# A change to a kernel

A Trainium2 kernel in raw Bass for eight cores. Each change is traced through the code before it is run; then its result is given, and at the end why.

## The inputs

From the reference program:

~~~python
D_MODEL = 1024
BATCH = 8
SEQ = 4096
DEPTH = 1
CHUNK = 64
Q_BLOCK = 128
N_MEM = 256
HEAD_DIM = 64
A_HEADS = 4
A_QK_DIM = HEAD_DIM
A_V_DIM = 2 * HEAD_DIM
B_HEADS = 8
B_DIM = HEAD_DIM
B_LEFT_CHUNKS = 8
B_BAND = B_LEFT_CHUNKS + 1
REL_CLIP = 128
C_HEADS = 4
C_DIM = 128
D_FF = 2816
ROPE_THETA = 10000.0
EPS = 1e-6
NEG = -1e30
N_BRANCH = 3
A_Q = A_HEADS * 2 * A_QK_DIM
A_V = A_HEADS * A_V_DIM
B_W = B_HEADS * B_DIM
C_W = C_HEADS * C_DIM
BRANCH_W = 512
IN_COLS = 2 * A_Q + A_V + 3 * B_W + C_W
def setup_inputs(seed: int = 0) -> dict:
    key = jax.random.key(seed)
    ks = iter(jax.random.split(key, 40))
    L, D, F = DEPTH, D_MODEL, D_FF
    def w(shape, fan_in):
        return jax.random.normal(next(ks), shape, jnp.float32) * (fan_in ** -0.5)
    def gain(shape):
        return 1.0 + 0.01 * jax.random.normal(next(ks), shape, jnp.float32)
    def small(shape, s):
        return s * jax.random.normal(next(ks), shape, jnp.float32)
    return {
        "x": jax.random.normal(next(ks), (BATCH, SEQ, D), jnp.float32),
        "mem": jax.random.normal(next(ks), (BATCH, N_MEM, D), jnp.float32),
        "ffn1_norm": gain((L, D)),
        "ffn1_wg": w((L, D, F), D),
        "ffn1_wu": w((L, D, F), D),
        "ffn1_wd": w((L, F, D), F),
        "mix_norm": gain((L, D)),
        "w_in": w((L, D, IN_COLS), D),
        "a_q_norm": gain((L, A_QK_DIM)),
        "a_k_norm": gain((L, A_QK_DIM)),
        "a_lambda": small((L, 4, A_QK_DIM), 0.1),
        "a_sub_norm": gain((L, A_V_DIM)),
        "b_q_norm": gain((L, B_DIM)),
        "b_k_norm": gain((L, B_DIM)),
        "b_rel_bias": small((L, B_HEADS, 2 * REL_CLIP + 1), 0.1),
        "mem_norm": gain((L, D)),
        "w_mem_kv": w((L, D, 2 * C_W), D),
        "c_q_norm": gain((L, C_DIM)),
        "c_k_norm": gain((L, C_DIM)),
        "w_gate": w((L, D, N_BRANCH * D), D),
        "b_gate": small((L, N_BRANCH * D), 0.01),
        "w_branch": w((L, N_BRANCH, BRANCH_W, D), BRANCH_W),
        "w_out": w((L, D, D), D),
        "ffn2_norm": gain((L, D)),
        "ffn2_wg": w((L, D, F), D),
        "ffn2_wu": w((L, D, F), D),
        "ffn2_wd": w((L, F, D), F),
        "final_norm": gain((L, D)),
    }
~~~

## The kernel

This version passes the check below. Parts that the changes do not touch are left out, as marked.

~~~python
import math
from contextlib import ExitStack
import numpy as np
import concourse.bass as bass
import concourse.mybir as mybir
from concourse.bass_utils import run_bass_kernel_spmd
F32 = mybir.dt.float32
BF16 = mybir.dt.bfloat16
AF = mybir.ActivationFunctionType
ALU = mybir.AluOpType
AX = mybir.AxisListType.X
D = 1024
SEQ = 4096
NMEM = 256
DFF = 2816
NFC = DFF // 128
T = 512
EPS = 1e-6
NSLOT = 4
SLOTW = 4096
LA = 6
LAMBDA_INIT = 0.8 - 0.6 * math.exp(-0.3 * 0)
PV_FFN1, PV_MIX, PV_FFN2, PV_FIN, PV_MEMN = 0, 8, 16, 24, 32
# ... lines 24 to 30 left out
CM_INV1024, CM_BD64, CM_C128, CM_ONES, CM_IDENT, CM_ROT, CM_MASKA, CM_ONESL, CM_ONESR, CM_SEL0, CM_SEL1 = range(11)
NCM = 11
NEG = -30000.0
SM_NEGLAM, SM_GSUB, SM_EPS, SM_ONE = 0, 1, 2, 8
CSCALE = 128.0 ** -0.5
# ... lines 36 to 60 left out
    for nm, w in units:
# ... lines 62 to 64 left out
UNITS, UOFF, WALLW = build_units()
# ... lines 66 to 97 left out
    wall = np.empty((128, WALLW), np.float32)
    for nm, w in UNITS:
# ... lines 100 to 128 left out
    cm = np.zeros((128, NCM, 128), np.float32)
# ... lines 130 to 149 left out
    pos = np.arange(S, dtype=np.float32)
# ... lines 151 to 159 left out
    bt = rel[:, idx]
    return np.ascontiguousarray(bt.transpose(1, 0, 2)).astype(np.float32)
class Dry:
    def then_inc(self, sem, value=1):
        return self
    def wait_ge(self, sem, value):
        return self
    def matmul(self, *a, **k):
        return self
    def activation(self, *a, **k):
        return self
    def copy(self, *a, **k):
        return self
    def mul(self, *a, **k):
        return self
    def tensor_tensor(self, *a, **k):
        return self
    def scalar_tensor_tensor(self, *a, **k):
        return self
# ... lines 179 to 188 left out
    def dma_start(self, *a, **k):
        return self
# ... lines 191 to 194 left out
    def wait_ge(self, name, sem, value):
        if value > self.seen.get(name, 0):
            self.seen[name] = value
            self.e.wait_ge(sem, value)
# ... lines 199 to 214 left out
    def sig(self, name, *key):
        n = self.count[name] = self.count.get(name, 0) + 1
        assert self.dry or self.value[(name, *key)] == n
        self.value[(name, *key)] = n
        return self._sem(name), 1
    def dsig(self, name, *key):
        n = self.count[name] = self.count.get(name, 0) + 16
        assert self.dry or self.value[(name, *key)] == n
        self.value[(name, *key)] = n
        return self._sem(name), 16
    def at(self, name, *key):
        return name, self._sem(name), (self.value.get((name, *key), 1) if self.dry else self.value[(name, *key)])
    def vacant(self, key, bank):
        b, n = self.need[bank]
        self.bank[key] = (bank, self.tenants[bank])
        self.tenants[bank] += 1
        self.need[bank] = (bank, self.tenants[bank])
        return f"free{b}", self._sem(f"free{b}"), n
# ... lines 233 to 237 left out
    def filled(self, key):
        return self.sig(f"full{self.bank[key][0]}", key)
    def full(self, key):
        return self.at(f"full{self.bank[key][0]}", key)
    def release(self, key):
        return self._sem(f"free{self.bank[key][0]}"), 1
    def released(self, key):
        b, n = self.bank.get(key, (0, 0))
        return f"free{b}", self._sem(f"free{b}"), n + 1
# ... lines 247 to 253 left out
    def take(self):
        b = self.banks[self.n % len(self.banks)]
        self.n += 1
        return b
JOBS = [(nm, i) for nm in ("ak", "av", "aq", "bk", "bv", "bq", "cq") for i in range(4)]
ROPED = ("ak", "aq")
TOKEN_MAJOR = ("av", "bv")
FM = [i for i, (nm, _) in enumerate(JOBS) if nm not in TOKEN_MAJOR]
RP = [i for i, (nm, _) in enumerate(JOBS) if nm in ROPED]
JOB = {j: i for i, j in enumerate(JOBS)}
JOB_CM = {"ak": CM_BD64, "aq": CM_BD64, "bk": CM_BD64, "bq": CM_BD64, "cq": CM_C128}
JOB_PV = {"ak": PV_AK, "aq": PV_AQ, "bk": PV_BK, "bq": PV_BQ, "cq": PV_CQ}
def build_program(S=SEQ, debug=False):
    NT = S // T
# ... lines 268 to 270 left out
    memT = nc.dram_tensor("memT", [D, NMEM], F32, kind="ExternalInput").ap()
    wall = nc.dram_tensor("wall", [128, WALLW], F32, kind="ExternalInput").ap()
    pvec_d = nc.dram_tensor("pvec", [128, NPV], F32, kind="ExternalInput").ap()
    cmat_d = nc.dram_tensor("cmat", [128, NCM * 128], F32, kind="ExternalInput").ap()
    cos_d = nc.dram_tensor("cosT", [128, S], F32, kind="ExternalInput").ap()
    sin_d = nc.dram_tensor("sinT", [128, S], F32, kind="ExternalInput").ap()
    btab_d = nc.dram_tensor("btab", [128, 8, 640], F32, kind="ExternalInput").ap()
    outT = nc.dram_tensor("outT", [D, S], F32, kind="ExternalOutput").ap()
    scr = nc.dram_tensor("scr", [128, WALLW], BF16, kind="Internal").ap()
# ... lines 280 to 286 left out
    x_sb = sb("x_sb", [128, 8, T], F32)
    hT = sb("hT", [128, 8, T], BF16)
    U = sb("U", [128, 24, T], BF16)
    wring = sb("wring", [128, NSLOT, SLOTW], BF16)
    cos_sb = sb("cos_sb", [128, T], F32)
    sin_sb = sb("sin_sb", [128, T], F32)
    BT = sb("BT", [128, 8, 640], BF16)
    mkT = sb("mkT", [128, 4, NMEM], BF16)
    mvc = sb("mvc", [128, 2, 4, AVW], BF16)
    cm = sb("cm", [128, NCM, 128], BF16)
# ... lines 297 to 304 left out
    psall = es.enter_context(nc.psum_tensor("psall", [128, 8, 512], F32))
    ps = [psall[:, i, :] for i in range(8)]
    def hid(fc):
        return U[:, fc, :]
    def C(i, m=128):
        return cm[:, i, 0:m]
# ... lines 311 to 321 left out
    ERING, BLAG = 7, 3
# ... lines 323 to 328 left out
    def a_weighted(t):
        nkb = 4 * t + 4
        plan, done = [], 0
# ... lines 332 to 343 left out
        plan[-1] += range(done, 4 * nkb)
        return plan
    Uf = U[:, 8:24, :].bitcast(F32).rearrange("p (k a) c -> p k (a c)", a=2)
    xflat = x_sb[:, :, :].rearrange("p a b -> p (a b)")
# ... lines 348 to 358 left out
    def gain(col):
        return pv[:, col:col + 1]
# ... lines 361 to 364 left out
    def job_dst(t, nm, i):
        if nm == "ak":
            return akT[:, i, t * T:(t + 1) * T]
        if nm == "aq":
            return aqT(i)
        if nm == "bk":
            return bkT[:, i, (t % 2) * T:(t % 2) * T + T]
        if nm == "bq":
            return bqT(i)
        if nm == "cq":
            return cqT(i)
        if nm == "av":
            return avc[:, t * 4 + i, :, 0:128]
        return bvc[:, (t * 4 + i) % 8, :, 0:64]
    per_tile = [f"ffn1_up{i}" for i in range(11)] + [f"ffn1_dn{dc}" for dc in range(8)]
    per_tile += ["in_ak", "in_av", "in_aq", "in_bk", "in_bv", "in_bq", "in_cq"]
    for dc in range(8):
        per_tile.append(f"gate{dc}")
        if dc % 2 == 0:
# ... lines 384 to 393 stand in the diff
    NORM_GAIN = (PV_FFN1, PV_MIX, PV_FFN2, PV_FIN)
    def b_blocks(t):
        return list(range(max(0, 4 * t - 4), 4 * t + 4))
    def b_cols(t, j):
# ... lines 398 to 400 left out
        return [(cc, j) for cc in range(4) for j in b_blocks(t)]
    def bank_of(key):
        return ps[V.bank[key][0]]
    def tick(tails):
# ... lines 405 to 418 stand in the diff
        def stat_mm(t, n, kc, square, bank=7):
            key = ("st", t, n)
            if kc == 0:
                q.wait_ge(*vacant(key, bank))
            mm = e.matmul(ps[bank][:, :], C(CM_INV1024), square, start=(kc == 0), stop=(kc == 7), skip_group_check=True)
            if kc == 7:
# ... lines 425 to 446 stand in the diff
                q.wait_ge(*vacant(key, b := nb.take()))
                q.wait_ge(*at("mksq", h))
                e.matmul(ps[b][:, 0:NMEM], C(CM_C128), sqh[:, h % 2, 0:NMEM], start=True, stop=True).then_inc(*filled(key))
            unit_end[i] = ("mk", 3)
            i = unit("mv")
            for mb in range(2):
# ... lines 453 to 459 stand in the diff
        def ffn(t, f):
            nb = Rotation(range(7))
            n_in, n_out = (0, 1) if f == 1 else (2, 3)
            for fc in range(NFC):
                if fc % 2 == 0:
                    i = unit(f"ffn{f}_up{fc // 2}")
                for part in range(2):
                    key = ("gu"[part], t, f, fc)
                    q.wait_ge(*vacant(key, b := nb.take()))
                    for kc in range(8):
                        q.wait_ge(*at("h", t, n_in, kc))
                        mm = e.matmul(ps[b][:, :], Wv(i, ((2 * (fc % 2) + part) * 8 + kc) * 128, 128), hT[:, kc, :],
                                      start=(kc == 0), stop=(kc == 7))
                    mm.then_inc(*filled(key))
                unit_end[i] = key
                if f == 1 and fc == 0 and t > 0:
                    q.wait_ge(*at("xsq", t - 1, 3, 7))
                    stat_mm(t - 1, 3, 7, U[:, 23, :])
            nb.over(range(6))
            for dc in range(8):
                i = unit(f"ffn{f}_dn{dc}")
                key = ("dn", t, f, dc)
                q.wait_ge(*vacant(key, b := nb.take()))
                for fc in range(NFC):
                    q.wait_ge(*released(("u", t, f, fc)))
                    mm = e.matmul(ps[b][:, :], Wv(i, fc * 128, 128), hid(fc), start=(fc == 0), stop=(fc == NFC - 1))
                mm.then_inc(*filled(key))
                unit_end[i] = key
                if dc >= 1:
                    q.wait_ge(*at("xsq", t, n_out, dc - 1))
                    stat_mm(t, n_out, dc - 1, U[:, 22 + (dc - 1) % 2, :])
                if f == 2 and t + 1 < NT and dc in (0, 2):
# ... lines 492 to 494 left out
            if f == 1 or t + 1 == NT:
                q.wait_ge(*at("xsq", t, n_out, 7))
                stat_mm(t, n_out, 7, U[:, 23, :])
# ... lines 498 to 503 stand in the diff
                    if ci == 0:
                        slot[nm] = unit(f"in_{nm}")
                    i = slot[nm]
                    key = ("pj", t, step)
                    q.wait_ge(*vacant(key, b := nb.take()))
                    for kc in range(8):
                        q.wait_ge(*at("h", t, 1, kc))
                        if nm in TOKEN_MAJOR:
                            mm = e.matmul(ps[b][:, :], hT[:, kc, ci * 128:(ci + 1) * 128], Wv(i, kc * 512, 512),
                                          start=(kc == 0), stop=(kc == 7))
                        else:
                            mm = e.matmul(ps[b][:, :], Wv(i, (ci * 8 + kc) * 128, 128), hT[:, kc, :],
                                          start=(kc == 0), stop=(kc == 7))
                    mm.then_inc(*filled(key))
                    unit_end[i] = key
                if step - 1 in FM:
                    key = ("hs", t, step - 1)
                    q.wait_ge(*vacant(key, b := nb.take()))
                    q.wait_ge(*at("hsq", t, step - 1))
                    e.matmul(ps[b][:, :], C(JOB_CM[JOBS[step - 1][0]]), sqh[:, FM.index(step - 1) % 2, :],
                             start=True, stop=True).then_inc(*filled(key))
                if step - 2 in RP:
                    key = ("rt", t, step - 2)
                    q.wait_ge(*vacant(key, b := nb.take()))
                    q.wait_ge(*released(("pj", t, step - 2)))
                    e.matmul(ps[b][:, :], C(CM_ROT), qn[:, RP.index(step - 2) % 2, :],
                             start=True, stop=True).then_inc(*filled(key))
        def a_tail(t, h, nb):
# ... lines 532 to 534 left out
            q.wait_ge(*vacant(key, b := nb.take()))
            q.wait_ge(*at("onorm", t, h))
            for qb in range(4):
                mm = e.matmul(ps[b][:, qb * 128:qb * 128 + 128], onorm[:, qb, :], C(CM_IDENT), start=(qb == 0),
                              stop=(qb == 3), skip_group_check=True)
            mm.then_inc(*filled(key))
            yield
        def attention_a(t, tails, nb):
# ... lines 543 to 545 left out
            def weighted(n):
# ... lines 547 to 554 left out
                for comp in range(2):
                    E = a_exp(n, comp)
                    q.wait_ge(*released(("aS", t, h, j, comp)))
                    for qb in range(qb0, 4):
                        g = 4 * comp + qb
                        mm = e.matmul(ps[g // 3][:, (g % 3) * 129:(g % 3) * 129 + 129], E[:, qb * 128:qb * 128 + 128],
# ... lines 561 to 564 left out
            for n, (h, j) in enumerate(order):
# ... lines 566 to 573 left out
                for comp in range(2):
                    rows = slice(comp * 64, comp * 64 + 64)
                    mm = e.matmul(ps[bs[comp]][:, c0:T], akT[rows, h, j * 128:(j + 1) * 128], aqT(h)[rows, c0:T],
                                  start=True, stop=not diag, skip_group_check=True)
                    if diag:
                        mm = e.matmul(ps[bs[comp]][:, c0:c0 + 128], C(CM_IDENT), C(CM_MASKA), start=False,
# ... lines 580 to 602 left out
        def attention_b(t, tails):
# ... lines 604 to 622 left out
            for n, (cc, j) in enumerate(order):
# ... lines 624 to 629 left out
                for half in range(2):
                    rows = slice(half * 64, half * 64 + 64)
                    mm = e.matmul(ps[b + half][:, 0:c1 - c0], bkT[rows, cc, (j % 8) * 128:(j % 8 + 1) * 128],
# ... lines 633 to 647 left out
        def attention_c(t, tails):
            nb = Rotation((4, 5, 6, 7))
            q.wait_ge(*at("mones"))
            q.wait_ge(*released(("mv", 1)))
            for step in range(6):
# ... lines 653 to 664 left out
                if 1 <= step < 5:
# ... lines 666 to 669 left out
                    for mb in range(2):
                        q.wait_ge(*released(("cS", t, h, mb)))
                        for qb in range(4):
                            mm = e.matmul(ps[bo + qb // 2][:, (qb % 2) * 129:(qb % 2) * 129 + 129],
# ... lines 674 to 676 left out
                if step >= 2:
                    h = step - 2
                    turn(("ctr", t, h), (h % 2) * 2, qn[:, h % 2, :], released(("cO", t, h)))
        def gates(t):
            nb = Rotation(range(7))
            for dc in range(8):
# ... lines 683 to 685 left out
                for n in range(3):
                    key = ("pg", t, dc, n)
                    q.wait_ge(*vacant(key, b := nb.take()))
                    for kc in range(8):
                        mm = e.matmul(ps[b][:, :], Wv(i, (n * 8 + kc) * 128, 128), hT[:, kc, :],
                                      start=(kc == 0), stop=(kc == 7))
                    mm.then_inc(*filled(key))
                unit_end[i] = key
                for n in range(3):
                    key = ("pb", t, dc, n)
                    q.wait_ge(*vacant(key, b := nb.take()))
                    for kc in range(4):
                        if n == 0:
                            q.wait_ge(*released(("otr", t, kc)))
                        else:
                            q.wait_ge(*released((("btr", "ctr")[n - 1], t, kc)))
                        mm = e.matmul(ps[b][:, :], Wv(ib, (((dc % 2) * 3 + n) * 4 + kc) * 128, 128), oT(n, kc),
                                      start=(kc == 0), stop=(kc == 3))
                    mm.then_inc(*filled(key))
                unit_end[ib] = key
            for dc in range(8):
# ... lines 707 to 709 left out
                q.wait_ge(*vacant(key, b := nb.take()))
                for kc in range(8):
                    q.wait_ge(*at("y", t, kc))
                    mm = e.matmul(ps[b][:, :], Wv(i, ((dc % 4) * 8 + kc) * 128, 128), yT(kc),
                                  start=(kc == 0), stop=(kc == 7))
                mm.then_inc(*filled(key))
                unit_end[i] = key
                if dc >= 1:
                    q.wait_ge(*at("xsq", t, 2, dc - 1))
# ... lines 719 to 725 stand in the diff
                    q.wait_ge(*at("x0sq" + "ad"[kc % 2], t, kc))
# ... lines 727 to 732 stand in the diff
            attention_c(t, tails)
            gates(t)
            ffn(t, 2)
    def act_program(e):
        q = Waits(e)
# ... lines 738 to 761 stand in the diff
                e.activation(out=sqh[:, h % 2, 0:NMEM], in_=bank_of(key)[:, 0:NMEM], func=AF.Square,
                             scale=1.0).then_inc(*sig("mksq", h))
                q.wait_ge(*full(("mkst", h)))
                if h >= 2:
                    q.wait_ge(*released(("mk", h - 2)))
                rstd(ftmp[:, h % 2, 0:NMEM], bank_of(("mkst", h))[:, 0:NMEM], ("mkst", h), "mkr", h)
            for mb in range(2):
                q.wait_ge(*full(("mv", mb)))
                e.copy(out=mvc[:, mb, :, 0:128],
                       in_=bank_of(("mv", mb))[:, :].rearrange("p (a c) -> p a c", c=128)).then_inc(*release(("mv", mb)))
        def x_square(t, n, dc, key):
            q.wait_ge(*released(key))
            if dc >= 2:
                q.wait_ge(*at("statmm", t, n, dc - 2))
            e.activation(out=U[:, 22 + dc % 2, :], in_=x_sb[:, dc, :], func=AF.Square,
                         scale=1.0).then_inc(*sig("xsq", t, n, dc))
        def norm(t, n):
            key = ("st", t, n)
            q.wait_ge(*full(key))
            if n == 0 and t > 0:
                q.wait_ge(*at("h", t - 1, 2, 7))
            elif n == 3 and t + 1 < NT:
                q.wait_ge(*at("h", t + 1, 0, 7))
            elif n == 1 and t > 0:
                q.wait_ge(*at("h", t - 1, 3, 7))
            elif n > 0:
                q.wait_ge(*at("h", t, n - 1, 7))
            rstd(rn, bank_of(key)[:, :], key, "r", t, n)
        def next_square(t, kc):
# ... lines 791 to 793 left out
            e.activation(out=xnext_sq(kc), in_=xnext(kc), func=AF.Square, scale=1.0).then_inc(*sig("nsq", t, kc))
        def ffn(t, f):
            for fc in range(NFC):
                sg = ftmp[:, fc % 3, :]
                if fc >= 3:
                    q.wait_ge(*released(("u", t, f, fc - 3)))
                elif f == 1 and t > 0:
# ... lines 801 to 803 left out
                q.wait_ge(*full(("g", t, f, fc)))
                e.activation(out=sg, in_=bank_of(("g", t, f, fc))[:, :], func=AF.Exp,
                             scale=-1.0).then_inc(*sig("sig1", t, f, fc))
                q.wait_ge(*at("sig1", t, f, fc))
                e.activation(out=sg, in_=sg, func=AF.Ln, bias=one_ap, scale=1.0).then_inc(*sig("sig2", t, f, fc))
                q.wait_ge(*at("sig2", t, f, fc))
                e.activation(out=sg, in_=sg, func=AF.Exp, scale=-1.0).then_inc(*sig("sig3", t, f, fc))
            n = 1 if f == 1 else 3
            if f == 2 and t + 1 < NT:
                for kc in range(4):
                    next_square(t + 1, kc)
            for dc in range(8):
                x_square(t, n, dc, ("dn", t, f, dc))
                if f == 2 and t + 1 < NT:
                    if dc == 1:
                        for kc in range(4, 8):
                            next_square(t + 1, kc)
                    if dc == 2:
                        norm(t + 1, 0)
            if f == 1 or t + 1 == NT:
# ... lines 824 to 832 stand in the diff
                               in_=bank_of(key)[:, :].rearrange("p (a c) -> p a c", c=128)).then_inc(*release(key))
                    elif nm == "bv":
                        e.copy(out=job_dst(t, nm, ci),
                               in_=bank_of(key)[:, :].rearrange("p (a c) -> p a c", c=64)).then_inc(*release(key))
                    else:
                        m = FM.index(step)
                        if m >= 2:
                            q.wait_ge(*full(("hs", t, FM[m - 2])))
                        e.activation(out=sqh[:, m % 2, :], in_=bank_of(key)[:, :], func=AF.Square,
                                     scale=1.0).then_inc(*sig("hsq", t, step))
                if step - 1 in FM:
                    m = FM.index(step - 1)
                    q.wait_ge(*full(("hs", t, step - 1)))
                    if m >= 2:
                        q.wait_ge(*released(("pj", t, FM[m - 2])))
                    rstd(ftmp[:, m % 2, :], bank_of(("hs", t, step - 1))[:, :], ("hs", t, step - 1), "hr", t, step - 1)
        def a_tail(t, h):
# ... lines 850 to 852 left out
            e.activation(out=asm[:, 12:16], in_=asm[:, 8:12], func=AF.Ln, bias=eps_ap,
                         scale=1.0 / 128).then_inc(*sig("oln", t, h))
            q.wait_ge(*at("oln", t, h))
            e.activation(out=asm[:, 12:16], in_=asm[:, 12:16], func=AF.Exp, scale=-0.5).then_inc(*sig("or", t, h))
            yield
        def attention_a(t, tails):
            nkb = 4 * t + 4
            for h in range(4):
                for j in range(nkb):
                    c0 = max(j - 4 * t, 0) * 128
                    if h * nkb + j >= ERING:
                        ph, pj = divmod(h * nkb + j - ERING, nkb)
                        q.wait_ge(*at("apv", t, ph, pj))
                    for comp in range(2):
                        key = ("aS", t, h, j, comp)
                        q.wait_ge(*full(key))
                        e.activation(out=a_exp(h * nkb + j, comp)[:, c0:T], in_=bank_of(key)[:, c0:T],
                                     func=AF.Exp, scale=0.125).then_inc(*release(key))
# ... lines 871 to 876 left out
        def attention_b(t, tails):
            order = b_order(t)
            for n, (cc, j) in enumerate(order):
# ... lines 880 to 883 left out
                q.wait_ge(*full(("bS", t, cc, j)))
                b = V.bank[key][0]
                e.activation(out=b_exp(n)[:, :, 0:c1 - c0], in_=psall[:, b:b + 2, 0:c1 - c0], func=AF.Exp,
                             scale=0.125).then_inc(*release(key))
                tick(tails)
                tick(tails)
                if cc == 0 and j == order[-1][1]:
                    while tails:
                        tick(tails)
        def attention_c(t):
            for h in range(4):
                for mb in range(2):
                    key = ("cS", t, h, mb)
                    if h == 3:
                        q.wait_ge(*at("cpv", t, 0, mb))
                    q.wait_ge(*full(key))
                    e.activation(out=etmp[:, (2 * h + mb) % 6, :], in_=bank_of(key)[:, :], func=AF.Exp,
                                 scale=CSCALE).then_inc(*release(key))
        def gates(t):
            for dc in range(8):
                for n in range(3):
                    key = ("pg", t, dc, n)
                    gf = ftmp[:, n, :]
                    q.wait_ge(*full(key))
                    e.activation(out=gf, in_=bank_of(key)[:, :], func=AF.Exp, bias=smb[:, dc * 3 + n:dc * 3 + n + 1],
                                 scale=-1.0).then_inc(*release(key))
                    q.wait_ge(*released(key))
                    e.activation(out=gf, in_=gf, func=AF.Ln, bias=one_ap, scale=1.0).then_inc(*sig("gate2", t, dc, n))
                    if dc >= 2:
                        q.wait_ge(*at("y", t, dc - 2))
                    q.wait_ge(*at("gate2", t, dc, n))
                    e.activation(out=etmp[:, (dc * 3 + n) % 6, :], in_=gf, func=AF.Exp,
                                 scale=-1.0).then_inc(*sig("gate3", t, dc, n))
            for dc in range(8):
# ... lines 918 to 924 stand in the diff
                    q.wait_ge(*at(f"xl{kc // 4}", t))
                    e.activation(out=U[:, kc, :], in_=x_sb[:, kc, :], func=AF.Square,
# ... lines 927 to 933 stand in the diff
            attention_c(t)
            gates(t)
            ffn(t, 2)
    def dve_program(e):
        q = Waits(e)
        def setup():
            e.memset(eps_ap, EPS).then_inc(*sig("eps"))
            e.memset(one_ap, 1.0).then_inc(*sig("ones"))
# ... lines 942 to 954 left out
                                op=ALU.mult).then_inc(*sig("lammul", g))
            for g in range(2):
                q.wait_ge(*at("lammul", g))
                e.reduce_sum(out=sm[:, 4 + g:5 + g], in_=lamt[:, 64 * g:64 * g + 64], axis=AX).then_inc(*sig("lamsum", g))
# ... lines 959 to 972 stand in the diff
                                       in1=ftmp[:, h % 2, 0:NMEM], op0=ALU.mult,
# ... lines 974 to 982 stand in the diff
                src = xnext(kc) if n == 0 and t > 0 else x_sb[:, kc, :]
                e.scalar_tensor_tensor(out=dst, in0=src, scalar=gain(NORM_GAIN[n] + kc), in1=rn,
                                       op0=ALU.mult, op1=ALU.mult).then_inc(*sig("h", t, n, kc))
        def ffn(t, f):
            for fc in range(NFC):
# ... lines 988 to 991 left out
                q.wait_ge(*full(ku))
                q.wait_ge(*released(kg))
# ... lines 994 to 998 left out
            for dc in range(8):
                key = ("dn", t, f, dc)
                q.wait_ge(*full(key))
                if f == 1 and t > 0:
                    q.wait_ge(*at(f"xl{dc // 4}", t))
                e.scalar_tensor_tensor(out=x_sb[:, dc, :], in0=bank_of(key)[:, :], scalar=0.5, in1=x_sb[:, dc, :],
                                       op0=ALU.mult, op1=ALU.add).then_inc(*release(key))
                if f == 2 and t + 1 < NT and 3 <= dc <= 5:
                    norm(t + 1, 0, range(8)[3 * dc - 9:3 * dc - 6])
            if f == 1 or t + 1 == NT:
# ... lines 1009 to 1014 stand in the diff
                    key = ("pj", t, step - 1)
                    dst = job_dst(t, nm, ci)
                    if nm in ROPED:
                        k = RP.index(step - 1)
                        dst = qn[:, k % 2, :]
                        if k >= 2:
                            q.wait_ge(*full(("rt", t, RP[k - 2])))
                            q.wait_ge(*at("t1", t, RP[k - 2]))
                    q.wait_ge(*at("hr", t, step - 1))
                    e.scalar_tensor_tensor(out=dst, in0=bank_of(key)[:, :], scalar=gain(JOB_PV[nm]),
                                           in1=ftmp[:, m % 2, :], op0=ALU.mult, op1=ALU.mult).then_inc(*release(key))
                if step - 2 in RP:
                    i = step - 2
                    nm, ci = JOBS[i]
                    t1, t2 = ftmp[:, 2 + RP.index(i) % 2, :], ftmp[:, 4, :]
                    key = ("rt", t, i)
                    q.wait_ge(*at("sin", t))
                    q.wait_ge(*full(key))
                    if RP.index(i) >= 1:
                        q.wait_ge(*at("rope", t, RP[RP.index(i) - 1]))
                    e.tensor_tensor(out=t2, in0=bank_of(key)[:, :], in1=sin_sb[:, :], op=ALU.mult).then_inc(*release(key))
                    q.wait_ge(*at("t1", t, i))
                    q.wait_ge(*released(key))
                    e.tensor_tensor(out=job_dst(t, nm, ci), in0=t1, in1=t2, op=ALU.add).then_inc(*sig("rope", t, i))
        def a_tail(t, h):
# ... lines 1040 to 1042 left out
            e.tensor_copy(out=oraw[:, 6:8, :].rearrange("p b c -> p (b c)"),
                          in_=ps[2][:, 0:258]).then_inc(*release(("ao", t, h, 1)))
            for x in range(2):
                q.wait_ge(*released(("ao", t, h, x)))
# ... lines 1047 to 1069 left out
            for qb in range(4):
                if qb == 2 and h == 3:
                    yield
                mm = e.scalar_tensor_tensor(out=onorm[:, qb, :], in0=odiff[:, qb, :], scalar=asm[:, 12 + qb:13 + qb],
# ... lines 1074 to 1114 left out
        def attention_b(t, tails):
            order = b_order(t)
            q.wait_ge(*at("btexp"))
            for n, (cc, j) in enumerate(order):
                qlo, qhi, c0, c1 = b_cols(t, j)
                E = b_exp(n)[:, :, 0:c1 - c0]
# ... lines 1121 to 1131 left out
        def attention_c(t, tails):
            while tails:
                tick(tails)
            for step in range(6):
                if 1 <= step < 5:
# ... lines 1137 to 1144 left out
                    q.wait_ge(*full(("ctr", t, h - 2) if h >= 2 else ("btr", t, 2 + h)))
# ... lines 1146 to 1148 left out
                if step >= 2:
                    key = ("ctr", t, step - 2)
                    q.wait_ge(*full(key))
                    e.tensor_copy(out=oT(2, step - 2), in_=bank_of(key)[:, :]).then_inc(*release(key))
        def gates(t):
            fa, fb = ftmp[:, 3, :], ftmp[:, 4, :]
            for dc in range(8):
                for n in range(3):
                    key = ("pb", t, dc, n)
                    q.wait_ge(*at("gate3", t, dc, n))
                    q.wait_ge(*full(key))
# ... lines 1160 to 1165 left out
                    if n == 1:
                        q.wait_ge(*released(("pb", t, dc, 0)))
                        q.wait_ge(*released(key))
                        e.tensor_tensor(out=fa, in0=fa, in1=fb, op=ALU.add).then_inc(*sig("ysum", t, dc))
                q.wait_ge(*released(key))
                e.tensor_tensor(out=yT(dc), in0=fa, in1=fb, op=ALU.add).then_inc(*sig("y", t, dc))
            for dc in range(8):
                key = ("po", t, dc)
                q.wait_ge(*full(key))
                e.tensor_tensor(out=x_sb[:, dc, :], in0=bank_of(key)[:, :], in1=x_sb[:, dc, :],
# ... lines 1176 to 1182 stand in the diff
                    q.wait_ge(*at(f"xl{kc // 4}", t))
                    e.tensor_tensor(out=U[:, kc, :], in0=x_sb[:, kc, :], in1=x_sb[:, kc, :],
                                    op=ALU.mult).then_inc(*sig("x0sqd", t, kc))
# ... lines 1186 to 1191 stand in the diff
            attention_c(t, tails)
            gates(t)
# ... lines 1194 to 1214 stand in the diff
                    q.wait_ge(*at("y", t - 1, 7))
                q.wait_ge(*at("cos", t))
# ... lines 1217 to 1245 stand in the diff
            e.dma_start(out=sin_sb[:, :], in_=sin_d[:, t * T:(t + 1) * T]).then_inc(*dsig("sin", t))
        def next_x(t, kcs):
            for kc in kcs:
                e.dma_start(out=xnext(kc), in_=xsrc[:, kc, t * T:(t + 1) * T]).then_inc(*dsig(f"xn{kc}", t))
        def store(t, hf):
# ... lines 1251 to 1275 stand in the diff
            q.wait_ge(*at(f"st{hf}", NT - 1))
    dry = Dry()
    for program in (pe_program, act_program, dve_program, pool_program, sp_program):
        program(dry)
# ... lines 1280 to 1301 left out
def make_core_inputs(inputs, b, S=SEQ, shared=None):
    x = np.asarray(inputs["x"])
    mem = np.asarray(inputs["mem"])
    d = dict(shared)
    d["xT"] = np.ascontiguousarray(x[b, :S].T)
    d["memT"] = np.ascontiguousarray(mem[b].T)
    return d
def make_shared(inputs, S=SEQ):
    inp = {k: np.asarray(v, dtype=np.float32) for k, v in inputs.items() if k not in ("x", "mem")}
    cmat, cosT, sinT = build_consts(S)
    return {
        "wall": build_wall(inp),
# ... lines 1314 to 1319 left out
def kernel(**inputs):
    x = np.asarray(inputs["x"])
    B, S, _ = x.shape
# ... lines 1323 to 1330 left out
~~~

## The check

Each version is built for the chip and then run in the instruction-level simulator with its race detector on. The run must end, and the outputs must be finite and agree with the reference within bounds. A version can fail by a data race, a semaphore race, a deadlock, NaN or inf, wrong values, a read of memory that it has not written, or a refusal by the build. The simulator fills memory that was never written with NaN and refuses most reads of bytes that still belong to an earlier tile.

## Change 1, to the kernel above

~~~diff
--- before.py
+++ after.py
@@ -384,10 +384,30 @@
             per_tile.append(f"br{dc // 2}")
     per_tile += ["wo0", "wo1"]
     per_tile += [f"ffn2_up{i}" for i in range(11)] + [f"ffn2_dn{dc}" for dc in range(8)]
-    stream = ["mk", "mv"] + per_tile * NT
-    PT = len(per_tile)
     UIDX = {nm: k for k, (nm, w) in enumerate(UNITS)}
+    UOFF["mem"] = (0, 2 * 8 * NMEM)
+    stream = []
+    for t in range(NT):
+        for nm in per_tile:
+            if t == 0 and nm == "in_ak":
+                stream.append((t, "mem"))
+            stream.append((t, nm))
+            if t == 0 and nm == "in_cq":
+                stream += [(t, "mk"), (t, "mv")]
+    place = {u: i for i, u in enumerate(stream)}
     unit_end = {}
+    def home(nm):
+        return UIDX[nm] % 3
+    def is_cast(i):
+        t, nm = stream[i]
+        return nm != "mem" and (nm in ("mk", "mv") or t <= home(nm))
+    def is_kept(i):
+        t, nm = stream[i]
+        return nm not in ("mem", "mk", "mv") and t == home(nm) and t + 1 < NT
+    i_mem = place[0, "mem"]
+    memx = wring[:, i_mem % NSLOT, :].bitcast(F32).rearrange("p (k s) -> p k s", k=8)
+    memh = U[:, 16:20, :].rearrange("p a (b s) -> p (a b) s", b=2)
+    memsq = U[:, 20:24, :].rearrange("p a (b s) -> p (a b) s", b=2)
     V = Values()
     sig, dsig, at = V.sig, V.dsig, V.at
     vacant, beside, filled, full, release, released = V.vacant, V.beside, V.filled, V.full, V.release, V.released
@@ -405,14 +425,22 @@
         for g in list(tails):
             if next(g, "end") == "end":
                 tails.remove(g)
+    def landed(i):
+        return at(("cast" if is_cast(i) else "w") + str(i % NSLOT), i)
+    def slot_waits(q, i):
+        k = i - NSLOT
+        if k >= 0:
+            q.wait_ge(*(at("mh", 7) if k == i_mem else full(unit_end[k])))
+            if is_kept(k):
+                q.wait_ge(*at(f"kept{k % NSLOT}", k))
     def pe_program(e):
         q = Waits(e)
         pos = [0]
         def unit(name):
             i = pos[0]
-            assert stream[i] == name, (stream[i], name)
+            assert stream[i][1] == name, (stream[i], name)
             pos[0] += 1
-            q.wait_ge(*at(f"w{i % NSLOT}", i))
+            q.wait_ge(*landed(i))
             return i
         def Wv(i, off, n):
             return wring[:, i % NSLOT, off:off + n]
@@ -425,22 +453,23 @@
                 mm.then_inc(*filled(key))
             else:
                 mm.then_inc(*sig("statmm", t, n, kc))
+        def memory_norm(b):
+            key = ("ms",)
+            pos[0] += 1
+            q.wait_ge(*vacant(key, b))
+            for kc in range(8):
+                q.wait_ge(*at("msq", kc // 4))
+                mm = e.matmul(ps[b][:, 0:NMEM], C(CM_INV1024), memsq[:, kc, :], start=(kc == 0), stop=(kc == 7))
+            mm.then_inc(*filled(key))
         def memory():
             nb = Rotation(range(8))
-            q.wait_ge(*at("cm"))
-            key = ("ms",)
-            q.wait_ge(*vacant(key, b := nb.take()))
-            for kc in range(8):
-                q.wait_ge(*at("msq", kc // 4))
-                mm = e.matmul(ps[b][:, 0:NMEM], C(CM_INV1024), U[:, kc, 0:NMEM], start=(kc == 0), stop=(kc == 7))
-            mm.then_inc(*filled(key))
             i = unit("mk")
             for h in range(4):
                 key = ("mk", h)
                 q.wait_ge(*vacant(key, b := nb.take()))
                 for kc in range(8):
                     q.wait_ge(*at("mh", kc))
-                    mm = e.matmul(ps[b][:, 0:NMEM], Wv(i, (h * 8 + kc) * 128, 128), hT[:, kc, 0:NMEM],
+                    mm = e.matmul(ps[b][:, 0:NMEM], Wv(i, (h * 8 + kc) * 128, 128), memh[:, kc, :],
                                   start=(kc == 0), stop=(kc == 7))
                 mm.then_inc(*filled(key))
                 key = ("mkst", h)
@@ -453,7 +482,7 @@
                 key = ("mv", mb)
                 q.wait_ge(*vacant(key, b := nb.take()))
                 for kc in range(8):
-                    mm = e.matmul(ps[b][:, :], hT[:, kc, mb * 128:(mb + 1) * 128], Wv(i, kc * 512, 512),
+                    mm = e.matmul(ps[b][:, :], memh[:, kc, mb * 128:(mb + 1) * 128], Wv(i, kc * 512, 512),
                                   start=(kc == 0), stop=(kc == 7))
                 mm.then_inc(*filled(key))
             unit_end[i] = ("mv", 1)
@@ -498,6 +527,8 @@
         def projections(t):
             nb = Rotation(range(8))
             slot = {}
+            if t == 0:
+                memory_norm(nb.take())
             for step in range(len(JOBS) + 2):
                 if step < len(JOBS):
                     nm, ci = JOBS[step]
@@ -719,7 +750,7 @@
                     stat_mm(t, 2, dc - 1, U[:, 22 + (dc - 1) % 2, :])
             q.wait_ge(*at("xsq", t, 2, 7))
             stat_mm(t, 2, 7, U[:, 23, :])
-        memory()
+        q.wait_ge(*at("cm"))
         for t in range(NT):
             if t == 0:
                 for kc in range(8):
@@ -727,6 +758,8 @@
                     stat_mm(t, 0, kc, U[:, kc, :])
             ffn(t, 1)
             projections(t)
+            if t == 0:
+                memory()
             tails, nb = [], Rotation((3, 4, 5, 6, 7))
             attention_a(t, tails, nb)
             attention_b(t, tails)
@@ -738,24 +771,19 @@
         def setup():
             q.wait_ge(*at("lamsum", 1))
             e.activation(out=sm[:, 6:8], in_=sm[:, 4:6], func=AF.Exp).then_inc(*sig("lamexp"))
-            for hh in range(2):
-                q.wait_ge(*at("bt", hh))
-                stg = xflat[:, 0:2560].rearrange("p (h c) -> p h c", h=4)
-                e.mul(out=BT[:, hh * 4:(hh + 1) * 4, :], in_=stg, mul=8.0).then_inc(*sig("btcopy", hh))
-            q.wait_ge(*at("btmask", 1))
-            e.activation(out=BT[:, :, :], in_=BT[:, :, :], func=AF.Exp, scale=0.125).then_inc(*sig("btexp"))
         def rstd(out, p, key, name, *event):
             e.activation(out=out, in_=p, func=AF.Ln, bias=eps_ap, scale=1.0).then_inc(*release(key))
             q.wait_ge(*released(key))
             e.activation(out=out, in_=out, func=AF.Exp, scale=-0.5).then_inc(*sig(name, *event))
-        def memory():
-            q.wait_ge(*at("memx"))
-            for g in range(2):
-                e.activation(out=U[:, 4 * g:4 * g + 4, 0:NMEM], in_=x_sb[:, 4 * g:4 * g + 4, 0:NMEM],
-                             func=AF.Square, scale=1.0).then_inc(*sig("msq", g))
-            q.wait_ge(*at("ones"))
+        def memory_norm():
             q.wait_ge(*full(("ms",)))
             rstd(rn[:, 0:NMEM], bank_of(("ms",))[:, 0:NMEM], ("ms",), "mr")
+        def memory_square():
+            q.wait_ge(*landed(i_mem))
+            for g in range(2):
+                e.activation(out=memsq[:, 4 * g:4 * g + 4, :], in_=memx[:, 4 * g:4 * g + 4, :],
+                             func=AF.Square, scale=1.0).then_inc(*sig("msq", g))
+        def memory():
             for h in range(4):
                 key = ("mk", h)
                 q.wait_ge(*full(key))
@@ -824,9 +852,17 @@
                 norm(t, n)
         def projections(t):
             for step in range(len(JOBS) + 1):
+                if t == 0 and step == 4:
+                    memory_norm()
                 if step < len(JOBS):
                     nm, ci = JOBS[step]
                     key = ("pj", t, step)
+                    if t == 0 and nm in TOKEN_MAJOR:
+                        hb = 4 * TOKEN_MAJOR.index(nm) + ci
+                        q.wait_ge(*at("btmask", 1))
+                        bexp = e.activation(out=BT[:, hb, :], in_=BT[:, hb, :], func=AF.Exp, scale=1.0)
+                        if hb == 7:
+                            bexp.then_inc(*sig("btexp"))
                     q.wait_ge(*full(key))
                     if nm == "av":
                         e.copy(out=job_dst(t, nm, ci),
@@ -918,7 +954,6 @@
                 x_square(t, 2, dc, ("po", t, dc))
             norm(t, 2)
         setup()
-        memory()
         for t in range(NT):
             if t == 0:
                 for kc in range(0, 8, 2):
@@ -927,7 +962,11 @@
                                  scale=1.0).then_inc(*sig("x0sqa", t, kc))
                 norm(t, 0)
             ffn(t, 1)
+            if t == 0:
+                memory_square()
             projections(t)
+            if t == 0:
+                memory()
             tails = []
             attention_a(t, tails)
             attention_b(t, tails)
@@ -959,14 +998,16 @@
             q.wait_ge(*at("lamexp"))
             e.scalar_tensor_tensor(out=sm[:, SM_NEGLAM:SM_NEGLAM + 1], in0=sm[:, 7:8], scalar=-LAMBDA_INIT,
                                    in1=sm[:, 6:7], op0=ALU.add, op1=ALU.subtract).then_inc(*sig("neglam"))
-            q.wait_ge(*at("btcopy", 1))
+        def mask_bias():
+            q.wait_ge(*at("bt"))
             e.memset(BT[64:128, :, 0:64], NEG).then_inc(*sig("btmask", 0))
             e.memset(BT[0:64, :, 4 * 128 + 64:4 * 128 + 128], NEG).then_inc(*sig("btmask", 1))
-        def memory():
+        def memory_norm():
             q.wait_ge(*at("mr"))
             for kc in range(8):
-                e.scalar_tensor_tensor(out=hT[:, kc, 0:NMEM], in0=x_sb[:, kc, 0:NMEM], scalar=gain(PV_MEMN + kc),
+                e.scalar_tensor_tensor(out=memh[:, kc, :], in0=memx[:, kc, :], scalar=gain(PV_MEMN + kc),
                                        in1=rn[:, 0:NMEM], op0=ALU.mult, op1=ALU.mult).then_inc(*sig("mh", kc))
+        def memory():
             for h in range(4):
                 q.wait_ge(*at("mkr", h))
                 e.scalar_tensor_tensor(out=mkT[:, h, :], in0=bank_of(("mk", h))[:, 0:NMEM], scalar=gain(PV_CK),
@@ -974,9 +1015,7 @@
                                        op1=ALU.mult).then_inc(*release(("mk", h)))
         def norm(t, n, kcs=range(8)):
             q.wait_ge(*at("r", t, n))
-            if n == 0 and t == 0:
-                q.wait_ge(*full(("mv", 1)))
-            elif n == 0:
+            if n == 0 and t > 0:
                 q.wait_ge(*full(("u", t - 1, 2, NFC - 1)))
             for kc in kcs:
                 dst = hT[:, kc, :] if n < 3 else Uf[:, kc, :]
@@ -1009,6 +1048,10 @@
                 norm(t, 1 if f == 1 else 3)
         def projections(t):
             for step in range(len(JOBS) + 2):
+                if t == 0 and step == 2:
+                    mask_bias()
+                if t == 0 and step == 6:
+                    memory_norm()
                 if step - 1 in FM:
                     nm, ci = JOBS[step - 1]
                     m = FM.index(step - 1)
@@ -1176,7 +1219,6 @@
                                 op=ALU.add).then_inc(*release(key))
             norm(t, 2)
         setup()
-        memory()
         for t in range(NT):
             if t == 0:
                 for kc in range(1, 8, 2):
@@ -1186,6 +1228,8 @@
                 norm(t, 0)
             ffn(t, 1)
             projections(t)
+            if t == 0:
+                memory()
             tails = []
             attention_a(t, tails)
             attention_b(t, tails)
@@ -1194,21 +1238,15 @@
             ffn(t, 2)
     def pool_program(e):
         q = Waits(e)
-        done = [0]
-        def cast_to(k):
-            while done[0] <= min(k, len(UNITS) - 1):
-                i = done[0]
-                o, w = UOFF[UNITS[i][0]]
-                if i >= LA:
-                    q.wait_ge(*at(f"w{(i - LA) % NSLOT}", i - LA))
-                e.dma_start(out=scr[:, o:o + w], in_=wall[:, o:o + w]).then_inc(*dsig(f"cast{i % LA}", i))
-                done[0] += 1
-        e.dma_start(out=cm[:, :, :], in_=cmat_d.rearrange("p (a b) -> p a b", a=NCM)).then_inc(*dsig("cm"))
-        cast_to(LA - 1)
-        for t in range(NT):
-            for k, i in enumerate(RP):
-                if t == 0:
-                    cast_to(UIDX[f"in_{JOBS[i][0]}"] + 2 + LA)
+        def load(i):
+            if is_cast(i):
+                slot_waits(q, i)
+                o, w = UOFF[stream[i][1]]
+                e.dma_start(out=wring[:, i % NSLOT, 0:w], in_=wall[:, o:o + w]).then_inc(*dsig(f"cast{i % NSLOT}", i))
+        def rope(t, nm):
+            for i in range(4):
+                i = JOB[nm, i]
+                k = RP.index(i)
                 if k >= 2:
                     q.wait_ge(*at("rope", t, RP[k - 2]))
                 elif t > 0:
@@ -1217,29 +1255,31 @@
                 q.wait_ge(*released(("pj", t, i)))
                 e.tensor_tensor(out=ftmp[:, 2 + k % 2, :], in0=qn[:, k % 2, :], in1=cos_sb[:, :],
                                 op=ALU.mult).then_inc(*sig("t1", t, i))
-            if t == 0:
-                cast_to(len(UNITS) - 1)
+        e.dma_start(out=cm[:, :, :], in_=cmat_d.rearrange("p (a b) -> p a b", a=NCM)).then_inc(*dsig("cm"))
+        for i, (t, nm) in enumerate(stream):
+            if i == 1:
+                q.wait_ge(*at("xl0", 0))
+                q.wait_ge(*at("xl1", 0))
+            k = i - NSLOT
+            if k >= 0 and stream[k][1] in ("in_ak", "in_aq"):
+                rope(stream[k][0], stream[k][1][3:])
+            load(i)
+            if (t, nm) == (0, "mem"):
+                e.dma_start(out=BT[:, :, :], in_=btab_d).then_inc(*dsig("bt"))
     def sp_program(e):
         q = Waits(e)
         e.dma_start(out=pv[:, :], in_=pvec_d[:, 0:PV_LAM]).then_inc(*dsig("pv"))
         e.dma_start(out=lamv, in_=pvec_d[:, PV_LAM:NPV]).then_inc(*dsig("lam"))
-        for hh in range(2):
-            if hh == 1:
-                q.wait_ge(*at("btcopy", 0))
-            stg = xflat[:, 0:2560].rearrange("p (h c) -> p h c", h=4)
-            e.dma_start(out=stg, in_=btab_d[:, hh * 4:(hh + 1) * 4, :]).then_inc(*dsig("bt", hh))
-        q.wait_ge(*at("btcopy", 1))
-        e.dma_start(out=x_sb[:, :, 0:NMEM], in_=memT.rearrange("(k p) s -> p k s", p=128)).then_inc(*dsig("memx"))
         xsrc = xT.rearrange("(k p) s -> p k s", p=128)
         def tile_data(t):
             for hf in range(2):
-                if t == 0:
-                    q.wait_ge(*at("mh", 4 * hf + 3))
-                    q.wait_ge(*at("msq", hf))
-                else:
+                if t > 0:
                     store(t - 1, hf)
                 e.dma_start(out=x_sb[:, 4 * hf:4 * hf + 4, :],
                             in_=xsrc[:, 4 * hf:4 * hf + 4, t * T:(t + 1) * T]).then_inc(*dsig(f"xl{hf}", t))
+            if t > 0:
+                rotations(t)
+        def rotations(t):
             if t > 0:
                 q.wait_ge(*at("rope", t - 1, RP[-1]))
             e.dma_start(out=cos_sb[:, :], in_=cos_d[:, t * T:(t + 1) * T]).then_inc(*dsig("cos", t))
@@ -1251,25 +1291,38 @@
             q.wait_ge(*at("h", t, 3, 4 * hf + 3))
             e.dma_start(out=outT.rearrange("(k p) s -> p k s", p=128)[:, 4 * hf:4 * hf + 4, t * T:(t + 1) * T],
                         in_=Uf[:, 4 * hf:4 * hf + 4, :]).then_inc(*dsig(f"st{hf}", t))
-        for i, nm in enumerate(stream):
-            t, p = divmod(i - 2, PT)
-            if i == 4:
-                tile_data(0)
-            elif t > 0 and p == 5:
-                tile_data(t)
-            if t >= 0 and t + 1 < NT:
-                if p == per_tile.index("ffn2_up3"):
+        def load(i):
+            t, nm = stream[i]
+            o, w = UOFF[nm]
+            slot_waits(q, i)
+            if nm == "mem":
+                e.dma_start(out=memx, in_=memT.rearrange("(k p) s -> p k s", p=128)).then_inc(*dsig(f"w{i % NSLOT}", i))
+            else:
+                k = place[home(nm), nm]
+                q.wait_ge(*at(f"kept{k % NSLOT}", k))
+                e.dma_start(out=wring[:, i % NSLOT, 0:w], in_=scr[:, o:o + w]).then_inc(*dsig(f"w{i % NSLOT}", i))
+        def keep(i):
+            if i >= 0 and is_kept(i):
+                o, w = UOFF[stream[i][1]]
+                q.wait_ge(*landed(i))
+                e.dma_start(out=scr[:, o:o + w], in_=wring[:, i % NSLOT, 0:w]).then_inc(*dsig(f"kept{i % NSLOT}", i))
+        tile_data(0)
+        for i, (t, nm) in enumerate(stream):
+            if i - place[t, per_tile[0]] == 5:
+                if t == 0:
+                    rotations(0)
+                else:
+                    tile_data(t)
+            if t + 1 < NT:
+                if nm == "ffn2_up3":
                     q.wait_ge(*at("y", t, 7))
                     next_x(t + 1, range(5))
-                elif p == per_tile.index("ffn2_dn4"):
+                elif nm == "ffn2_dn4":
                     q.wait_ge(*released(("u", t, 2, NFC - 1)))
                     next_x(t + 1, range(5, 8))
-            o, w = UOFF[nm]
-            if i < len(UNITS):
-                q.wait_ge(*at(f"cast{i % LA}", i))
-            if i >= NSLOT:
-                q.wait_ge(*full(unit_end[i - NSLOT]))
-            e.dma_start(out=wring[:, i % NSLOT, 0:w], in_=scr[:, o:o + w]).then_inc(*dsig(f"w{i % NSLOT}", i))
+            if not is_cast(i):
+                load(i)
+            keep(i - 2)
         for hf in range(2):
             store(NT - 1, hf)
         for hf in range(2):
~~~

### Trace

1. Hunks in order.
 - Stream: entries become `(t, nm)` pairs; "mem" goes in before tile 0's `in_ak`, and mk, mv go after `in_cq`. New helpers are `home`, `is_cast` and `is_kept`; new views are `memx` (ring slot), `memh` (U 16:20) and `memsq` (U 20:24).
 - `landed` and `slot_waits` pick semaphores cast0-3, w0-3 and kept0-3.
 - PE: `memory_norm` consumes the "mem" position and fills ("ms",); `memory` moves after `projections(0)`.
 - ACT: the bias copy/exp pair is removed and BT is exponentiated per head at the av/bv steps; `memory_square` follows ffn1, and `memory_norm` runs at step 4.
 - DVE: `mask_bias` runs at step 2, `memory_norm` (signals mh) at step 6, and `memory` after the projections.
 - Pool: cast loads go straight to the ring, `rope` is interleaved with them, and BT is loaded by a DMA.
 - SP: non-cast loads, `keep` stores to scr, and `rotations` split out.

2. Stream indices for tile 0. ffn1_up0..10 take 0..10 and ffn1_dn0..7 take 11..18. Next come "mem" at 19, in_ak 20, in_av 21, in_aq 22, in_bk 23, in_bv 24, in_bq 25, in_cq 26, mk 27, mv 28, gate0 29. So `i_mem` = 19, slot 3. `memx` is 4096 bf16 = 2048 fp32 = 8 x 256, which fits SLOTW exactly.

3. Does PE's position counter agree with this? After ffn(0,1) it stands at 19; `memory_norm` does `pos[0] += 1`, giving 20. The assertion in `unit("in_ak")` then meets `stream[20][1]` = "in_ak". After in_cq it is 27 = mk. The counts match.

4. Which queue loads what? For t=0, `t <= home(nm)` holds for every unit, since `UIDX % 3` is at least 0. Thus 0..18 and 20..26 are cast by Pool, as are mk and mv, while "mem" is loaded by SP. Pool's DMA from fp32 `wall` to bf16 `wring` is a cast, and the Trainium skill ties casting to GpSimd-issued DMA. BT, fp32 to bf16, is also on Pool. Legal.

5. Early trips on Pool. i=0 loads without a slot wait; i=1 waits xl0 and xl1, which SP issues in `tile_data(0)` with no prior wait. i=4 waits `full(unit_end[0])`, the g/u matmul end of ffn1_up0, which PE reaches from the first landed unit. i=19: SP's `load(19)` waits `full(unit_end[15])` and SP fetches memx, while Pool issues BT. i=20, 21, 22 wait for units 16, 17, 18 (the dn groups). All of these can be met.

6. Removed waits. ACT's `q.wait_ge(*at("ones"))` went with the old `memory`. Is `eps_ap` still ordered before `rstd`? ACT's setup still waits `at("lamsum", 1)`, whose producer follows both memsets in DVE's program, and the Trainium skill calls the VectorE queue strict FIFO. Lines 942 to 954 are left out, so whether DVE itself also waits for those memsets cannot be seen. No failure follows from the printed lines. PE's wait on cm stays, before the tile loop.

7. memsq overwrites U 20..23, which ffn1 used as hidden 20, 21 and squares 22, 23. ACT runs `memory_square` after `norm(0, 1)`, which waits `full(("st", 0, 1))`. That is signalled by the last stat matmul, issued after the last dn matmul, and matmuls complete in program order. Closed. For `rn`, ACT at step 4 has already waited for pj 0, whose matmuls needed all of h(0,1), so DVE's reads of rn are over.

8. Now the reuse of slot 3. Index 23 (in_bk) has k = 23 - 4 = 19 = `i_mem`, so `slot_waits` takes `at("mh", 7)`. Since in_bk of tile 0 is cast, the wait sits in Pool's instruction stream. Who signals mh? Only DVE's `memory_norm`, run at `if t == 0 and step == 6`. What must DVE do before step 6?

9. DVE steps 2 to 5. At step 2, `mask_bias` waits for bt, issued by Pool at i=19: satisfiable. Then job 0's scaling was already done at step 1, and `step - 2 in RP` is true with i=0 (RP = 0..3, 8..11). It does `q.wait_ge(*full(key))` for ("rt",0,0), then `q.wait_ge(*at("t1", t, i))`. Steps 3, 4 and 5 do the same for jobs 1, 2 and 3. So step 6 lies behind t1(0,0..3).

10. Who signals t1(0,0)? Only Pool's `rope`: `.then_inc(*sig("t1", t, i))`. Pool calls it under `k = i - NSLOT` with `stream[k][1] in ("in_ak", "in_aq")`. in_ak is index 20, so the call comes at trip i=24, at the head of that trip.

11. Order on Pool: trip 23 calls no rope (stream[19] is "mem") and then `load(23)`, which waits mh 7. Trip 24 runs rope "ak". Both go through the same `q` on one in-order stream, so the tensor_tensor for t1(0,0) cannot issue until mh reaches 8 increments.

12. Can anything break the cycle? Could a wait already have been seen? `Waits` skips only values already reached, and mh has not been waited on before; with no DVE `memory_norm` executed the count is 0. Could the wait be placed on SP instead? No: `if not is_cast(i)` skips 23 there. Could DVE pass t1 with a lower value? t1(0,0) is the first t1 signal, value 1, and nothing has incremented it. The cycle is closed:
 - Pool waits for mh 7.
 - mh 7 waits for DVE step 6.
 - DVE step 2 waits for t1(0,0).
 - t1(0,0) waits for Pool trip 24.

13. The remaining places, briefly. ACT's step 4 waits for ("ms",), which PE fills at the start of `projections(0)` from msq; its `mr` then waits unused. BT's exp with scale 1.0 replaces the x8 then x0.125 pair, so the values agree. mk and mv projections come before attention C's reads of mkT and mvc. Whether U 16:24 overlaps aqT or other projection outputs depends on views whose definitions are left out.

14. Weighing. The cycle rests entirely on printed program order and semaphores, holds on every schedule, and strikes in tile 0's projections before any output. The overlap of memh or memsq with omitted views stays unproven. Expected: a stall, with Pool at its mh wait and DVE at its t1 wait.

Verdict before the run: it deadlocks (chance of passing: 3 in 100).

### Result

The version deadlocked.

~~~text
DeadlockException: Deadlock detected!
simulate(): machine quiescent with 5 timeline(s) still parked — deadlock:
  Core 0: DVE waits for PL, PL waits for DVE.
  Core 0: DVE is stuck at I-36238 (EventSemaphore, just before kernel.py:1081): s_t1 (Sem181) is 0 and must be >= 1. PL I-41941 (TensorTensor, kernel.py:1256) would add 1, but comes 4 instructions after I-41937, where PL is stuck; 63 more instructions would add to it.
  Core 0: PL is stuck at I-41937 (EventSemaphore, just before kernel.py:1245): s_mh (Sem128) is 0 and must be >= 8. DVE I-36264 (TensorScalarPtr, kernel.py:1008) would add 1, but comes 26 instructions after I-36238, where DVE is stuck; 7 more instructions would add to it.
  Core 0: ACT is stuck at I-26781 (EventSemaphore, just before kernel.py:775): s_full0 (Sem109) is 9 and must be >= 10. PE I-747 (Matmult, kernel.py:554) would add 1, but comes 2 instructions after I-745, where PE is stuck; 273 more instructions would add to it.
  Core 0: PE is stuck at I-745 (EventSemaphore, just before kernel.py:554): s_free0 (Sem107) is 8 and must be >= 9. DVE I-36309 (TensorScalarPtr, kernel.py:1067) would add 1, but comes 71 instructions after I-36238, where DVE is stuck; 338 more instructions would add to it.
  Core 0: SP is stuck at I-42380 (EventSemaphore, just before kernel.py:1308): s_cast3 (Sem124) is 64 and must be >= 80. PL I-41938 (DMACopy, kernel.py:1245) would add 16, but comes 1 instruction after I-41937, where PL is stuck; 24 more instructions would add to it.
~~~

## Trying a fix

Step 12 names the DVE–Pool cycle over s_t1 and s_mh. The ACT and PE lines show a second one. In tile 0 `memory_norm(nb.take())` gives ("ms",) bank 0. The ninth tenant of the eight-bank rotation, ("hs",0,2), needs that bank again: s_free0 is 8, needed 9. ACT releases ("ms",) only at step 4, yet at step 3 waits for that hs (s_full0 9, needed 10). Both norms must move: ACT's to step 1, after pj 0 has ordered the `rn` reads, and DVE's to step 2, before its first t1 wait. Moving `memory()` behind the projections also left ACT's first two `ftmp` writes there unordered against DVE's last two reads, for jobs 26 and 27. They need the releases of `FM[-2]` and `FM[-1]`.

~~~diff
--- before.py
+++ after.py
@@ -791,6 +791,5 @@
                              scale=1.0).then_inc(*sig("mksq", h))
                 q.wait_ge(*full(("mkst", h)))
-                if h >= 2:
-                    q.wait_ge(*released(("mk", h - 2)))
+                q.wait_ge(*released(("mk", h - 2) if h >= 2 else ("pj", 0, FM[h - 2])))
                 rstd(ftmp[:, h % 2, 0:NMEM], bank_of(("mkst", h))[:, 0:NMEM], ("mkst", h), "mkr", h)
             for mb in range(2):
@@ -853,5 +852,5 @@
         def projections(t):
             for step in range(len(JOBS) + 1):
-                if t == 0 and step == 4:
+                if t == 0 and step == 1:
                     memory_norm()
                 if step < len(JOBS):
@@ -1051,5 +1050,5 @@
                 if t == 0 and step == 2:
                     mask_bias()
-                if t == 0 and step == 6:
+                if t == 0 and step == 2:
                     memory_norm()
                 if step - 1 in FM:
~~~

ACT can release ("ms",) after pj 0, so PE gets bank 0 for hs 2. DVE then signals all eight mh counts before any t1 wait, and Pool reaches `rope`. The two added release waits depend on hr signals that ACT has already issued, so they close no cycle. Left-out views of U 16:24 may still overlap `memh` or `memsq`, and later tiles have not yet run; these are the main risks. Chance of passing: 68 in 100.

The patched version passed the check.

The run confirms that both norm moves together clear both stalls, and that `memh` and `memsq` survive the left-out views in the simulator; the patched version was not run on a chip. The patch cures the fault. DVE now waits for `mr` ahead of job 1's scaling, while Pool's `load(23)` still stands ahead of `rope`. So "Both norms must move" is too strict for DVE's norm: by the code, `rope` placed ahead of `load(23)` would also break the first cycle. No run tested the `ftmp` hunk alone, so the need for it rests on the code.

## Why change 1 failed

Two rules decide the case. A wait must not stand ahead of the work that its signaller needs, and a bank's release must not lie behind a result that needs the same bank. Both come from the code and the message. Before the change, Pool's in-order stream held no wait on a ring slot's memory norm, and `memory()` ran ahead of the projections, so ACT had released the bank of ms before any of their matmuls needed one. That early place also kept its `ftmp` writes clear of the projections' reads. A chip would hang too: the Trainium skill's page "Debugging Trainium Hangs" lists unsatisfiable semaphore waits.

The trace in hindsight. The forecast was right, and steps 8 to 12 decided it. Step 13 says truly that ACT's step 4 waits for ("ms",), but is false at "its `mr` then waits unused": ACT parks at step 3, so step 4 is never reached and `mr` is never signalled. That second cycle was missed. The trace also did not look at ACT's reuse of `ftmp` in `memory`, for which the patched version adds a wait. Step 6 rested partly on left-out lines, and step 13 left the omitted U views open; the deadlock settles neither, but the patched version also does without the wait on ones, keeps the same U views, and passes.

To carry over. When a wait, such as a load's wait for its slot, moves into an in-order stream that carries other work, check that nothing its signaller needs, directly or through other engines, stands behind it in that stream. When a new PSUM tenant joins a rotation, count to the bank's next user and check that the release does not lie behind that user's result.
